# A change to a kernel

A Trainium2 kernel in Tile. Each change is traced through the code before it is run; then its result is given, and at the end why.

## The inputs

From the reference program:

~~~python
D_MODEL = 1024
BATCH = 1
SEQ = 2048
DEPTH = 1
HEAD_DIM = 64
D_MIX = D_MODEL
RG_WIDTH = 3 * D_MIX // 8
HG_WIDTH = 3 * D_MIX // 8
SC_WIDTH = D_MIX - RG_WIDTH - HG_WIDTH
RG_HEADS = RG_WIDTH // HEAD_DIM
HG_HEADS = HG_WIDTH // HEAD_DIM
RG_CONV = 4
SC_CONV = 3
FFN_CONV = 3
RG_C = 8.0
HG_CHUNK = 64
D_FF = 2816
PLE_DIM = 256
EPS = 1e-6
PROJ_SIZES = [RG_WIDTH, RG_WIDTH,
              HG_WIDTH, HG_WIDTH, HG_WIDTH, HG_WIDTH,
              SC_WIDTH, SC_WIDTH, SC_WIDTH]
N_PROJ = sum(PROJ_SIZES)
PROJ_SPLITS = [int(s) for s in np.cumsum(PROJ_SIZES)[:-1]]
kernel_name = 'hymba_style_rglru_hgrn2_shortconv_hybrid'
_drawn_inputs = setup_inputs
def setup_inputs(seed: int = 0) -> dict:
    key = jax.random.key(seed)
    ks = jax.random.split(key, 24)
    n = jax.random.normal
    f32 = jnp.float32
    u = jax.random.uniform(ks[10], (DEPTH, RG_WIDTH), f32, 0.9, 0.999)
    a0 = u ** (1.0 / RG_C)
    rg_lambda = jnp.log(a0) - jnp.log1p(-a0)
    return {
        'x': n(ks[0], (BATCH, SEQ, D_MODEL), f32),
        'p': n(ks[1], (DEPTH, BATCH, SEQ, PLE_DIM), f32),
        'norm_mix_gain': 1.0 + 0.02 * n(ks[2], (DEPTH, D_MODEL), f32),
        'w_in': n(ks[3], (DEPTH, D_MODEL, N_PROJ), f32) * D_MODEL ** -0.5,
        'rg_conv_w': n(ks[4], (DEPTH, RG_CONV, RG_WIDTH), f32) * RG_CONV ** -0.5,
        'rg_conv_b': 0.01 * n(ks[5], (DEPTH, RG_WIDTH), f32),
        'rg_w_r': n(ks[6], (DEPTH, RG_HEADS, HEAD_DIM, HEAD_DIM), f32) * HEAD_DIM ** -0.5,
        'rg_b_r': 0.01 * n(ks[7], (DEPTH, RG_HEADS, HEAD_DIM), f32),
        'rg_w_i': n(ks[8], (DEPTH, RG_HEADS, HEAD_DIM, HEAD_DIM), f32) * HEAD_DIM ** -0.5,
        'rg_b_i': 0.01 * n(ks[9], (DEPTH, RG_HEADS, HEAD_DIM), f32),
        'rg_lambda': rg_lambda,
        'hg_lower_bounds': 0.1 * n(ks[11], (DEPTH, HG_WIDTH), f32),
        'sc_conv_w': n(ks[12], (DEPTH, SC_CONV, SC_WIDTH), f32) * SC_CONV ** -0.5,
        'mix_out_gain': 1.0 + 0.02 * n(ks[13], (DEPTH, D_MIX), f32),
        'w_out': n(ks[14], (DEPTH, D_MIX, D_MODEL), f32) * D_MIX ** -0.5,
        'norm_ffn_gain': 1.0 + 0.02 * n(ks[15], (DEPTH, D_MODEL), f32),
        'ffn_w_up': n(ks[16], (DEPTH, D_MODEL, 2 * D_FF), f32) * D_MODEL ** -0.5,
        'ffn_conv_w': n(ks[17], (DEPTH, FFN_CONV, 2 * D_FF), f32) * FFN_CONV ** -0.5,
        'ffn_w_down': n(ks[18], (DEPTH, D_FF, D_MODEL), f32) * D_FF ** -0.5,
        'ple_w_proj': n(ks[19], (DEPTH, PLE_DIM, D_MODEL), f32) * PLE_DIM ** -0.5,
        'ple_w_gate': n(ks[20], (DEPTH, D_MODEL, D_MODEL), f32) * D_MODEL ** -0.5,
        'final_norm_gain': 1.0 + 0.02 * n(ks[21], (D_MODEL,), f32),
    }
def setup_inputs(seed=0):
    import zlib
    import numpy as np
    out = dict(_drawn_inputs(seed))
    spreads = {}
    factors = {'rg_b_r': 23.712,
     'rg_b_i': 8.0,
     'mix_out_gain': 4.031,
     'norm_ffn_gain': 5.063,
     'final_norm_gain': 7.536}
    for name, (base, spread) in spreads.items():
        noise = np.random.default_rng([zlib.crc32(name.encode()), seed]).standard_normal(out[name].shape)
        drawn = base * np.exp(spread * noise) if base else spread * noise
        out[name] = __import__('jax').numpy.asarray(drawn.astype(out[name].dtype))
    for name, factor in factors.items():
        out[name] = (out[name] * factor).astype(out[name].dtype)
    return out
~~~

## The kernel

This version passes the check below.

~~~python
from contextlib import ExitStack
import numpy as np
import concourse.bass as bass
import concourse.tile as tile
from concourse import mybir
from concourse._compat import with_exitstack
F32 = mybir.dt.float32
F32R = mybir.dt.float32r
I32 = mybir.dt.int32
AF = mybir.ActivationFunctionType
ALU = mybir.AluOpType
AX = mybir.AxisListType
P = 128
SEQ = 2048
NH = 2
TH = SEQ // NH
CH = 512
NC = TH // CH
D = 1024
KD = D // P
DFF = 2816
NJ = DFF // P
PLE = 256
NP = PLE // P
EPS = 1e-6
C = 64
NL = 6
KQ = KD // 2
VCOLS = [("g1", 8), ("g2", 8), ("g3", 8), ("gm", 8), ("rcw", 12), ("rcb", 3), ("rbr", 3), ("rbi", 3),
         ("lam", 3), ("hlb", 3), ("scw", 6), ("fcw", 132)]
VOFF = {}
NV = 0
for _n, _w in VCOLS:
    VOFF[_n] = NV
    NV += _w
KIDENT, KONES, KBLK = 0, 128, 129
NK = 257
@with_exitstack
def trunk(ctx, tc, xT, pT, w_in, w_out, w_up, w_down, w_pp, w_pg, wr_bd, wi_bd, vecs, consts, masks, out):
    nc = tc.nc
    cp = ctx.enter_context(tc.tile_pool(name="cp", bufs=1))
    wp = ctx.enter_context(tc.tile_pool(name="wp", bufs=3))
    bp = ctx.enter_context(tc.tile_pool(name="bp", bufs=40))
    dp = ctx.enter_context(tc.tile_pool(name="dp", bufs=1, space=bass.MemoryType.DRAM))
    sp = ctx.enter_context(tc.tile_pool(name="sp", bufs=4))
    mm = ctx.enter_context(tc.tile_pool(name="mm", bufs=2, space=bass.MemoryType.PSUM))
    sm = ctx.enter_context(tc.tile_pool(name="sm", bufs=4, space=bass.MemoryType.PSUM))
    ACT = nc.scalar.activation
    TT = nc.vector.tensor_tensor
    TS = nc.vector.tensor_scalar
    STT = nc.vector.scalar_tensor_tensor
    MUL, ADD, SUB = ALU.mult, ALU.add, ALU.subtract
    MM = nc.tensor.matmul
    uid = [0]
    last_split = [None, None]
    def nm(s):
        uid[0] += 1
        return f"{s}_{uid[0]}"
    def t4(name="t4", dt=F32):
        return bp.tile([P, TH], dt, tag="b", name=nm(name))
    def split_chunk(src, name, eng=None):
        t = t4(name, F32R)
        split(t[:, :CH], t[:, CH:], src, eng)
        return t
    def t2(name="t2"):
        return sp.tile([P, CH], F32, tag="t2", name=nm(name))
    def ps2(name="ps2"):
        return mm.tile([P, TH], F32, tag="mm", name=nm(name))
    def ps1(n=CH, name="ps1"):
        return sm.tile([P, n], F32, tag="sm", name=nm(name))
    def cks(c):
        return slice(c * CH, (c + 1) * CH)
    pools = {}
    def ftile(name, dt=F32):
        return pools["ff"].tile([P, TH], dt, tag="ff", name=nm(name))
    GROUPS = [[j, j + 1] for j in range(0, NJ, 2)]
    FIRST = 2
    def ple_chunks(last):
        return [(0, CH), (CH, CH // 2), (CH + CH // 2, CH // 2)] if last else [(0, CH), (CH, CH)]
    def kc(w):
        return w.rearrange("p k c -> p (k c)")
    def raw_w(src):
        raw = wp.tile([P, D], F32, tag="wr", name=nm("wr"))
        dst = raw if len(src.shape) == 2 else raw.rearrange("p (a b) -> p a b", b=src.shape[2])
        nc.sync.dma_start(dst, src)
        return raw
    def whole(src, tile_of):
        raw = raw_w(src)
        hi, lo = tile_of("wh", F32R), tile_of("wl", F32R)
        split(hi, lo, raw)
        return hi, lo
    raws = {}
    QS = [slice(0, CH), slice(CH, D)]
    def raw_pair(ab):
        raw = wp.tile([P, D], F32, tag="wr", name=nm("wr"))
        for sl, src in zip(QS, ab):
            nc.sync.dma_start(raw[:, sl], src)
        return raw
    def quarter(j, i, k):
        return kc(w_up[i * NJ + j])[:, QS[k]]
    def raw_q(src):
        raw = pools["ff"].tile([P, CH], F32, tag="q", name=nm("q"), bufs=3)
        dst = raw if len(src.shape) == 2 else raw.rearrange("p (a b) -> p a b", b=src.shape[2])
        nc.sync.dma_start(dst, src)
        return raw
    def one(src):
        t = t4("wt", F32R)
        split(t[:, :CH], t[:, CH:], src)
        return t
    def sums(*key):
        raws[key] = pools["ff"].tile([P, D], F32, tag="s", name=nm("s"), bufs=1)
        return raws[key]
    def up_jobs(hf, j):
        a, b, s = (hf, j, 0), (hf, j, 1), (hf, j, 2)
        def load0():
            raws[a] = raw_pair((quarter(j, 0, 0), quarter(j, 1, 0)))
        def load1():
            raws[b] = raw_pair((quarter(j, 1, 1), quarter(j, 0, 1)))
        def s1():
            t = sums(*s)
            TT(t[:, QS[0]], raws[a][:, QS[1]], raws[b][:, QS[0]], op=ADD)
            TT(t[:, QS[1]], t[:, QS[0]], raws[a][:, QS[0]], op=SUB)
            return one(t[:, QS[0]])
        def s4():
            t = raws[s]
            TT(t[:, QS[0]], raws[b][:, QS[1]], t[:, QS[1]], op=SUB)
            return one(t[:, QS[0]])
        def s3():
            t = raws[s]
            TT(t[:, QS[1]], raws[a][:, QS[0]], raws[a][:, QS[1]], op=SUB)
            return one(t[:, QS[1]])
        if j < FIRST:
            return [(("f", hf, j, 0), load0, lambda: one(raws[a][:, QS[0]])),
                    (("f", hf, j, 1), None, lambda: one(raws[a][:, QS[1]])),
                    (("f", hf, j, 2), load1, lambda: one(raws[b][:, QS[1]])),
                    (("f", hf, j, 3), None, lambda: one(raws[b][:, QS[0]]))]
        return [((1, hf, j), load0, lambda: one(raws[a][:, QS[0]])),
                ((5, hf, j), load1, s1),
                ((6, hf, j), None, lambda: one(raws[s][:, QS[1]])),
                ((2, hf, j), None, lambda: one(raws[b][:, QS[1]])),
                ((3, hf, j), None, s4),
                ((7, hf, j), None, s3)]
    def last_job(hf, j):
        def load():
            raws[hf, j, 3] = raw_q(quarter(j, 1, 1))
        return (4, hf, j), load, lambda: one(raws[hf, j, 3])
    def down_jobs(hf, gi):
        js = GROUPS[gi]
        per = 4 // len(js)
        jobs = []
        for i in range(KD // per):
            def load(i=i):
                src = w_down[i * per : (i + 1) * per, :, js[0] : js[-1] + 1, :].rearrange("m p j c -> p m (j c)")
                raws[hf, gi, "d", i] = raw_q(src)
            jobs.append((("d", hf, gi, i), load, lambda i=i: one(raws[hf, gi, "d", i])))
        return jobs
    IN_UNITS = [9, 6, 12, 15, 10, 7, 13, 16, 11, 8, 14, 0, 3, 1, 4, 2, 5, 20, 22, 18, 21, 23, 19, 17]
    wlist = []
    for hf in range(NH):
        wlist += [(("in", hf, m), lambda m=m: whole(kc(w_in[m]), t4)) for m in IN_UNITS]
        wlist += [(("out", hf, c, m), lambda m=m: whole(kc(w_out[m]), t4)) for c in range(NC) for m in range(KD)]
        firsts = [up_jobs(hf, j) for j in range(FIRST)]
        wlist += [job for i in (0, 2) for jobs in firsts for job in jobs[i : i + 2]]
        for j in range(FIRST, NJ):
            jobs = up_jobs(hf, j)
            if j > FIRST:
                jobs.insert(2, last_job(hf, j - 1))
            wlist += jobs
            if j % 2 == 0 and j < NJ - 2:
                wlist += down_jobs(hf, j // 2 - 1)
        wlist.append(last_job(hf, NJ - 1))
        for gi in range(len(GROUPS) - 2, len(GROUPS)):
            wlist += down_jobs(hf, gi)
        wlist += [(("pg", hf, t, m), lambda m=m: whole(kc(w_pg[m]), t4)) for t in range(len(ple_chunks(hf == NH - 1))) for m in range(KD)]
    wlist = [job if len(job) == 3 else (job[0], None, job[1]) for job in wlist]
    wat = {job[0]: i for i, job in enumerate(wlist)}
    wmade = {}
    wpos = [0, 0]
    def w_upto(n):
        while wpos[1] < min(n, len(wlist)):
            key, _, make = wlist[wpos[1]]
            while wpos[0] <= wpos[1]:
                load = wlist[wpos[0]][1]
                wpos[0] += 1
                if load:
                    load()
            wpos[1] += 1
            wmade[key] = make()
    def w_get(*key, ahead=2, loads=0):
        n = wat[key] + 1 + ahead
        w_upto(n)
        while wpos[0] < min(n + loads, len(wlist)):
            load = wlist[wpos[0]][1]
            wpos[0] += 1
            if load:
                load()
        return wmade.pop(key)
    def w_mlp(*key):
        return w_get(*key, ahead=3, loads=3)
    def split(hi, lo, src, eng=None):
        i = ACT(hi, src, AF.Copy)
        last_split[:] = i, (eng or nc.vector).tensor_tensor(lo, src, hi.bitcast(F32), op=SUB)
    def wsl(w, k):
        return w[0][:, k * P : (k + 1) * P], w[1][:, k * P : (k + 1) * P]
    def mm3(ps, wk, rk, start, stop, **kw):
        MM(ps, wk[0], rk[0], start=start, stop=False, **kw)
        MM(ps, wk[0], rk[1], start=False, stop=False, **kw)
        MM(ps, wk[1], rk[0], start=False, stop=stop, **kw)
    def hsl(t):
        return t[:, :CH], t[:, CH:]
    def proj_gen(ps, w, hs, order=None, k0=0, k1=KD):
        order = order or list(range(KD))
        for i in range(k0, k1):
            k = order[i]
            mm3(ps, wsl(w, k), hsl(hs[k]), i == 0, i == len(order) - 1)
            yield
    def run(g):
        for _ in g:
            pass
    kt = cp.tile([P, KBLK], F32, name="kt")
    ident = kt[:, KIDENT : KIDENT + P]
    onecol = kt[:, KONES : KONES + 1]
    blk = cp.tile([P, P], F32R, name="blk")
    vt = cp.tile([P, NV], F32, name="vt")
    def vec(name, i):
        o = VOFF[name] + i
        return vt[:, o : o + 1]
    epsc = cp.tile([P, 1], F32, name="epsc")
    class Norm:
        def __init__(self):
            self.acc = None
        def add(self, src, eng=None, big=False):
            n = src.shape[-1]
            sq = (t4("sq") if big else t2("sq"))[:, :n]
            ACT(sq, src, AF.Square)
            if self.acc is not None:
                (eng or nc.vector).tensor_tensor(self.acc, self.acc, sq, op=ADD)
            else:
                self.acc = sq
        def rstd(self):
            n = self.acc.shape[-1] // P
            pm = ps1(n, "pm")
            for t in range(n):
                MM(pm[:, t : t + 1], self.acc[:, t * P : (t + 1) * P], onecol, start=True, stop=True)
            v = sp.tile([P, 16], F32, tag="tiny", name=nm("v"), bufs=4)
            m, r, s, u = (v[:, 4 * i : 4 * i + n] for i in range(4))
            TS(m, pm, 1.0 / D, EPS, op0=MUL, op1=ADD)
            ACT(s, m, AF.Sqrt)
            nc.vector.reciprocal(r, s)
            TT(u, r, r, op=MUL)
            TT(u, u, m, op=MUL)
            TS(u, u, -0.5, 1.5, op0=MUL, op1=ADD)
            TT(r, r, u, op=MUL)
            self.r = r
        def bcast(self):
            n = self.r.shape[-1]
            pr = ps1(n * P, name="pr")
            for t in range(n):
                MM(pr[:, t * P : (t + 1) * P], self.r[:, t : t + 1].to_broadcast([P, P]), ident, start=True, stop=True)
            return pr
    def head_norm(y, gain, scale=1.0):
        sq = [t2("sqh") for _ in range(NC)]
        parts = []
        for c in range(NC):
            ACT(sq[c], y[:, cks(c)], AF.Square, scale=scale)
            parts.append(split_chunk(sq[c], "sqp"))
        yield
        yield
        for c in range(NC):
            pm = head_sum(parts[c], "pmh")
            ACT(sq[c], pm, AF.Ln, bias=epsc)
        for c in range(NC):
            ACT(sq[c], sq[c], AF.Exp, scale=-0.5)
            STT(y[:, cks(c)], y[:, cks(c)], gain, sq[c], op0=MUL, op1=MUL)
    def head_sum(parts, name):
        ps = ps1(name=name)
        MM(ps, blk, parts[:, :CH], start=True, stop=False)
        MM(ps, blk, parts[:, CH:], start=False, stop=True)
        return ps
    ms = cp.tile([P, 64], F32, name="ms")
    nc.vector.memset(ms, 0.0)
    lam = vt[:, VOFF["lam"] : VOFF["lam"] + 3]
    c_neg, c_y, c_s, c_s2, c_p, nc8, pc8 = (ms[:, 3 * i : 3 * i + 3] for i in range(7))
    lbw, lbs, hlb, hom = (ms[:, 24 + 3 * i : 27 + 3 * i] for i in range(4))
    g8 = ms[:, 40:43]
    def derived():
        TS(c_neg, lam, -1.0, None, op0=MUL)
        TT(c_y, lam, c_neg, op=ALU.min)
        ACT(c_y, c_y, AF.Exp)
        hl = vt[:, VOFF["hlb"] : VOFF["hlb"] + 3]
        TT(lbw, hl, hl, op=SUB)
        ACT(lbw, lbw, AF.Exp)
        nc.vector.reciprocal(lbs, lbw)
        TT(lbw, lbw, lbs, op=MUL)
        TT(hlb, lbw, lbw, op=SUB)
        TS(hom, hlb, -1.0, 1.0, op0=MUL, op1=ADD)
        TS(c_s, c_y, 2.0, None, op0=ADD)
        nc.vector.reciprocal(c_s2, c_s)
        TT(c_s, c_y, c_s2, op=MUL)
        TT(c_s2, c_s, c_s, op=MUL)
        nc.vector.memset(c_p, 1.0 / 17)
        for i in (15, 13, 11, 9, 7, 5, 3, 1):
            TT(c_p, c_p, c_s2, op=MUL)
            TS(c_p, c_p, 1.0 / i, None, op0=ADD)
        TT(c_p, c_p, c_s, op=MUL)
        TS(c_neg, c_neg, 0.0, None, op0=ALU.max)
        STT(c_p, c_p, 2.0, c_neg, op0=MUL, op1=ADD)
        TS(pc8, c_p, 8.0, None, op0=MUL)
        TS(nc8, c_p, -8.0, None, op0=MUL)
        TS(g8, vt[:, VOFF["gm"] + 3 : VOFF["gm"] + 6], 0.125, None, op0=MUL)
    utail = cp.tile([P, 3, 3], F32, name="utail")
    ctail = cp.tile([P, 2, 2], F32, name="ctail")
    ftail = cp.tile([P, 2 * NJ, 2], F32, name="ftail")
    hcar = cp.tile([P, 3], F32, name="hcar")
    scar = cp.tile([P, 3, C], F32, name="scar")
    def conv(dst, src, taps, bias, tail, first, last):
        n = len(taps)
        if bias is None:
            ACT(dst, src, AF.Copy, scale=taps[0])
        else:
            ACT(dst, src, AF.Identity, scale=taps[0], bias=bias)
        for d in range(1, n):
            STT(dst[:, d:TH], src[:, 0 : TH - d], taps[d], dst[:, d:TH], op0=MUL, op1=ADD)
            if not first:
                STT(dst[:, 0:d], tail[:, n - 1 - d : n - 1], taps[d], dst[:, 0:d], op0=MUL, op1=ADD)
        if not last:
            nc.vector.tensor_copy(tail, src[:, TH - n + 1 : TH])
    def h_apply(dst, xs, gain, pr, pool=()):
        for k in range(KD):
            s = t2("hx")
            STT(s, xs[k], vec(gain, k), pr, op0=MUL, op1=MUL)
            dst[k] = split_chunk(s, "h", nc.gpsimd if k in pool else None)
            yield
    def h_raw(dst, xs, gain, ks):
        for k in ks:
            t = dst[k] = t4("h", F32R)
            ACT(t[:, :CH], xs[k], AF.Copy, scale=vec(gain, k))
            STT(t[:, CH:], xs[k], vec(gain, k), t[:, :CH].bitcast(F32), op0=MUL, op1=SUB)
    def stats_stream(hf, c):
        n = Norm()
        for k in range(KD):
            s = t2("xs")
            nc.gpsimd.dma_start(s, xT[k, :, hf * TH + c * CH : hf * TH + (c + 1) * CH])
            n.add(s)
        n.rstd()
        return n
    nc.vector.memset(epsc, EPS)
    warm = cp.tile([P, 1], F32, name="warm")
    ACT(warm, epsc, AF.Sqrt)
    h = [[None] * KD for _ in range(NC)]
    x0 = [[], []]
    def x_load(xs, hf, c, eng):
        t0 = hf * TH + c * CH
        for k in range(0, KD, 2):
            t = t4("xl")
            eng.dma_start(t.rearrange("p (k t) -> p k t", k=2), xT[k : k + 2, :, t0 : t0 + CH].rearrange("k p t -> p k t"))
            xs += [t[:, :CH], t[:, CH:]]
    nc.sync.dma_start(vt, vecs)
    w_upto(1)
    x_load(x0[0], 0, 0, nc.sync)
    w_upto(2)
    x_load(x0[1], 0, 1, nc.sync)
    nc.sync.dma_start(kt, consts[:, :KBLK])
    norms = [Norm(), Norm()]
    for c in range(NC):
        h_raw(h[c], x0[c], "g1", range(KD))
    nc.vector.memset(hcar, 0.0)
    nc.vector.memset(scar, 0.0)
    for hf in range(NH):
        first, last = hf == 0, hf == NH - 1
        T0 = hf * TH
        mx = tc.alloc_tile_pool(name=f"mx{hf}", bufs=1)
        accs, qzs = [], []
        for i in range(NC):
            t = mx.tile([P, 8, P], F32, name=nm("acc"))
            nc.gpsimd.memset(t, 0.0)
            accs.append(t)
        for i in range(2):
            t = mx.tile([P, 8, 2, C], F32, name=nm("qz"))
            nc.gpsimd.memset(t, 0.0)
            qzs.append(t)
        y = [None] * KD
        z = {}
        rgw = mx.tile([P, 2, 2, 3, P], F32R, name=nm("rgw"))
        mk = mx.tile([P, NL - 1, C], I32, name=nm("mk"))
        def mixer_consts():
            nc.scalar.dma_start(mk, masks)
            for i, src in enumerate((wr_bd, wi_bd)):
                t = t4("rgw")[:, : 3 * P].rearrange("p (a b) -> p a b", b=P)
                nc.scalar.dma_start(t, src)
                split(rgw[:, i, 0], rgw[:, i, 1], t)
        def hg_f(j, ps):
            f, K = t4("f"), t4("K")
            ACT(f, ps, AF.Sigmoid)
            TS(f, f, hom[:, j : j + 1], hlb[:, j : j + 1], op0=MUL, op1=ADD)
            TS(K, f, -1.0, 1.0, op0=MUL, op1=ADD)
            T = t4("T")
            tl = [f]
            o = 0
            for l in range(NL):
                n = TH >> (l + 1)
                src = tl[-1].rearrange("p (n two) -> p n two", two=2)
                dst = T[:, o : o + n]
                TT(dst, src[:, :, 0], src[:, :, 1], op=MUL)
                tl.append(dst)
                o += n
            z["K", j], z["T", j] = K, tl
        def hg_q(j, ps):
            Q, dv = t4("Q"), t4("dv")
            ACT(Q, ps, AF.Silu)
            K, f = z["K", j], z["T", j][0]
            TT(dv, Q, K, op=MUL)
            TT(Q, Q, f, op=MUL)
            parts = [split_chunk(dv[:, cks(c)], "dp") for c in range(NC)]
            Kv, Qv, Fv = (t.rearrange("p (n two) -> p n two", two=2) for t in (K, Q, f))
            e = t2("l0")
            TT(e, Qv[:, :, 1], Kv[:, :, 0], op=MUL)
            parts.append(split_chunk(e, "lp"))
            TT(Qv[:, :, 1], Qv[:, :, 1], Fv[:, :, 0], op=MUL)
            TT(Kv[:, :, 0], Kv[:, :, 0], Fv[:, :, 1], op=MUL)
            z["Q", j], z["dv", j], z["dp", j] = Q, dv, parts
        def hg_v(j, ps):
            v = t4("v")
            ACT(v, ps, AF.Copy)
            z["v", j] = v
        def hg_g(j, ps):
            sg = t4("sg")
            ACT(sg, ps, AF.Silu)
            z["sg", j] = sg
            if y[3 + j] is not None:
                TT(y[3 + j], y[3 + j], sg, op=MUL)
        def rg_u(j, ps):
            u = t4("u")
            conv(u, ps, [vec("rcw", j * 4 + 3 - d) for d in range(4)], vec("rcb", j), utail[:, j, :], first, last)
            z["u", j] = u
            z["up", j] = [split_chunk(u[:, cks(c)], "up") for c in range(NC)]
        def rg_g(j, ps):
            g = t4("ge")
            ACT(g, ps, AF.Gelu_apprx_tanh)
            z["ge", j] = g
        def sc_c(j, ps):
            cc = t4("cc")
            ACT(cc, ps, AF.Copy)
            z["cc", j] = cc
        def sc_v(j, ps):
            cc, yt = z["cc", j], t4("ysc")
            TT(cc, cc, ps, op=MUL)
            conv(yt, cc, [vec("scw", j * 3 + 2 - d) for d in range(3)], None, ctail[:, j, :], first, last)
            z["y", j] = yt
        def sc_b(j, ps):
            TT(z["y", j], z["y", j], ps, op=MUL)
        EVAC = [(9, hg_f), (6, hg_q), (12, hg_v), (15, hg_g), (0, rg_u), (3, rg_g), (20, sc_c), (22, sc_v), (18, sc_b)]
        def evac(m, ps):
            if first:
                t = t4("zr")
                TT(t, ps, rn[0], op=MUL)
                ps = t
            for b0, fn in EVAC:
                if b0 <= m < b0 + (3 if b0 < 18 else 2):
                    fn(m - b0, ps)
        done = [0]
        def gemm():
            ws, pss = [w_get("in", hf, m) for m in IN_UNITS[:2]], [ps2("pz"), ps2("pz")]
            for c in range(NC):
                for i in range(2):
                    yield from proj_gen(pss[i][:, cks(c)], ws[i], h[c])
                    if c == NC - 1:
                        evac(IN_UNITS[i], pss[i])
                        done[0] += 1
            for m in IN_UNITS[2:]:
                w, ps = w_get("in", hf, m), ps2("pz")
                for c in range(NC):
                    yield from proj_gen(ps[:, cks(c)], w, h[c])
                evac(m, ps)
                done[0] += 1
        G = gemm()
        def fill(n):
            for _ in range(n):
                if next(G, 1) == 1:
                    return
        def fill_to(units):
            while done[0] < units and next(G, 1) is None:
                pass
        def weave(chain, units, steps):
            quanta = (units - done[0]) * NC * KD
            i = 0
            for _ in chain:
                i += 1
                fill(max(0, round(quanta * i / steps) - round(quanta * (i - 1) / steps)))
            fill_to(units)
        def hg_chain(j):
            K, Q, dv, v, tl = (z[n, j] for n in ("K", "Q", "dv", "v", "T"))
            parts = z["dp", j]
            Vv, Dv = (t.rearrange("p (n two) -> p n two", two=2) for t in (v, dv))
            e = t2("l0")
            for c in range(NC):
                pd = head_sum(parts[c], "pd")
                STT(dv[:, cks(c)], v[:, cks(c)], 64.0, pd, op0=MUL, op1=MUL)
            pd = head_sum(parts[NC], "pd")
            STT(e, Vv[:, :, 0], 64.0, pd, op0=MUL, op1=MUL)
            TT(Dv[:, :, 1], Dv[:, :, 1], e, op=ADD)
            for l in range(1, NL):
                hb = 1 << l
                n = TH // (2 * hb)
                qz = qzs[l % 2]
                Kv = K.rearrange("p (n two h) -> p n two h", two=2, h=hb)
                Qv = Q.rearrange("p (n two h) -> p n two h", two=2, h=hb)
                Tv = tl[l].rearrange("p (n two) -> p n two", two=2)
                for hd in range(2):
                    rows = slice(hd * C, (hd + 1) * C)
                    ACT(qz[rows, :, hd, :].rearrange("p a (n h) -> p a n h", h=hb),
                        Q[rows, :].rearrange("p (a n two h) -> p a n two h", a=8, two=2, h=hb)[:, :, :, 1, :], AF.Copy)
                TT(Qv[:, :, 1, :], Qv[:, :, 1, :], Tv[:, :, 0:1].to_broadcast([P, n, hb]), op=MUL)
                yield
                pls = []
                for c in range(NC):
                    pl = ps1(name="pl")
                    for t in range(4):
                        tk = c * CH + t * P
                        MM(pl[:, t * P : (t + 1) * P], K[:, tk : tk + P], qz[:, c * 4 + t].rearrange("p a b -> p (a b)"),
                           start=True, stop=True)
                    pls.append(pl)
                TT(Kv[:, :, 0, :], Kv[:, :, 0, :], Tv[:, :, 1:2].to_broadcast([P, n, hb]), op=MUL)
                for c in range(NC):
                    av = accs[c].rearrange("p a (n two h) -> p a n two h", two=2, h=hb)[:, :, :, 1, :]
                    mv = mk[:, l - 1, :].rearrange("p (n h) -> p n h", h=hb)[:, None, :, :].to_broadcast([P, 8, C // hb, hb])
                    nc.vector.copy_predicated(av, mv, pls[c].rearrange("p (a n h) -> p a n h", a=8, h=hb))
            yield
            prevS = scar[:, j, :]
            for c in range(NC):
                vT, kT = t2("vT"), t2("kT")
                for src, dst in ((v, vT), (K, kT)):
                    pt = ps1(name="pt")
                    for t in range(4):
                        tk = c * CH + t * P
                        nc.tensor.transpose(pt[:, t * P : (t + 1) * P], src[:, tk : tk + P], ident)
                    ACT(dst, pt, AF.Copy)
                yield
                pu = [ps1(4 * C, "pu"), ps1(4 * C, "pu")]
                for n in range(8):
                    t, rows = n // 2, slice((n % 2) * C, (n % 2) * C + C)
                    for hd in range(2):
                        cols = slice(t * P + hd * C, t * P + (hd + 1) * C)
                        MM(pu[n % 2][hd * C : (hd + 1) * C, t * C : (t + 1) * C], kT[rows, cols], vT[rows, cols],
                           start=True, stop=True)
                S = mx.tile([P, 8, C], F32, tag="S", name=nm("S"), bufs=2)
                Sin = []
                for n in range(8):
                    Sin.append(prevS)
                    STT(S[:, n, :], prevS, tl[NL][:, c * 8 + n : c * 8 + n + 1],
                        pu[n % 2][:, (n // 2) * C : (n // 2 + 1) * C], op0=MUL, op1=ADD)
                    prevS = S[:, n, :]
                pi = ps1(name="pi")
                for t in range(4):
                    for hd in range(2):
                        MM(pi[hd * C : (hd + 1) * C, t * P : (t + 1) * P], vT[:, t * P + hd * C : t * P + (hd + 1) * C],
                           accs[c][:, t * 2 + hd, :], start=True, stop=True)
                TT(dv[:, cks(c)], dv[:, cks(c)], pi, op=ADD)
                yield
                po = ps1(name="po")
                for n in range(8):
                    for hd in range(2):
                        rows = slice(hd * C, (hd + 1) * C)
                        MM(po[rows, n * C : (n + 1) * C], Sin[n][rows, :],
                           Q[rows, c * CH + n * C : c * CH + (n + 1) * C], start=True, stop=True)
                TT(dv[:, cks(c)], dv[:, cks(c)], po, op=ADD)
            if not last:
                nc.vector.tensor_copy(scar[:, j, :], prevS)
            yield from head_norm(dv, g8[:, j : j + 1], 0.125)
            if ("sg", j) in z:
                TT(dv, dv, z["sg", j], op=MUL)
            y[3 + j] = dv
        def rg_chain(j):
            u = z["u", j]
            parts = z["up", j]
            gates = [t4("r"), t4("ig")]
            for c in range(NC):
                for gi, bname in ((0, "rbr"), (1, "rbi")):
                    pg = ps1(name="pg")
                    mm3(pg, (rgw[:, gi, 0, j], rgw[:, gi, 1, j]), hsl(parts[c]), True, True)
                    ACT(gates[gi][:, cks(c)], pg, AF.Sigmoid, bias=vec(bname, j))
            r, ig = gates
            a = t4("a")
            ACT(a, r, AF.Exp, scale=nc8[:, j : j + 1])
            ACT(r, r, AF.Tanh, scale=pc8[:, j : j + 1])
            TT(u, u, ig, op=MUL)
            yield
            ACT(ig, a, AF.Square)
            STT(r, ig, 1.0, r, op0=ADD, op1=MUL)
            ACT(r, r, AF.Sqrt)
            TT(u, u, r, op=MUL)
            nc.vector.tensor_tensor_scan(u, a, u, 0.0 if first else hcar[:, j : j + 1], op0=MUL, op1=ADD)
            if not last:
                nc.vector.tensor_copy(hcar[:, j : j + 1], u[:, TH - 1 : TH])
            TT(u, u, z["ge", j], op=MUL)
            yield
            yield from head_norm(u, vec("gm", j))
            y[j] = u
        def sc_chain(j):
            yield
            yield from head_norm(z["y", j], vec("gm", 6 + j))
            y[6 + j] = z["y", j]
        order = [3, 4, 0, 1, 2, 6, 7, 5]
        ys = [[None] * KD for _ in range(NC)]
        def ysplit(k):
            for c in range(NC):
                ys[c][k] = split_chunk(y[k][:, cks(c)], "ys")
        if first:
            rn = [t4("rn")]
            fill(KD)
            for c in range(NC):
                for k in range(KD):
                    norms[c].add(x0[c][k], None, True)
                norms[c].rstd()
                fill(6)
                ACT(rn[0][:, cks(c)], norms[c].bcast(), AF.Copy)
            with tc.issue_after(last_split[0].ins), tc.issue_after(last_split[1].ins):
                derived()
            t = t4("blk")[:, :P]
            nc.scalar.dma_start(t, consts[:, KBLK:])
            ACT(blk, t, AF.Copy)
        mixer_consts()
        fill_to(4)
        weave(hg_chain(0), 8, 13)
        weave(hg_chain(1), 11, 13)
        weave(hg_chain(2), 15, 13)
        weave(rg_chain(0), 17, 4)
        weave(rg_chain(1), 19, 4)
        weave(rg_chain(2), 21, 4)
        weave(sc_chain(0), 23, 3)
        for k in order[:6]:
            ysplit(k)
        weave(sc_chain(1), 24, 3)
        ysplit(7)
        mx.release()
        pools["ff"] = ff = tc.alloc_tile_pool(name=f"ff{hf}", bufs=6)
        x = [None] * KD
        xd = [dp.tile([P, TH], F32, name=nm("xd")) for _ in range(KD)]
        def out_evac(c, m, ps, n):
            xr = t2("xr")
            nc.gpsimd.dma_start(xr, xT[m, :, T0 + c * CH : T0 + (c + 1) * CH])
            if c == 0:
                x[m] = t4("x")
            TT(x[m][:, cks(c)], xr, ps, op=ADD)
            n.add(x[m][:, cks(c)])
            if c == NC - 1:
                nc.gpsimd.dma_start(xd[m], x[m])
        X = {i: [None] * KQ for i in range(1, 8)}
        h0, h1 = [], []
        def hx(dst, k, c, pr):
            STT(dst, x[k][:, cks(c)], vec("g2", k), pr, op0=MUL, op1=MUL)
        def h2_first(pr):
            for i in range(KQ):
                t = t4("h0")
                h0.extend([t[:, :CH], t[:, CH:]])
            for k in range(KD):
                hx(h0[k], k, 0, pr)
                X[1 if k < KQ else 2][k % KQ] = split_chunk(h0[k], "h")
                yield
        def h2_second(pr):
            for i in range(KQ):
                t = t4("h1")
                h1.extend([t[:, :CH], t[:, CH:]])
            for q in range(KQ):
                hx(h1[q], q, 1, pr)
                TT(h0[q], h1[q], h0[q], op=SUB)
                X[5][q] = split_chunk(h0[q], "h")
            yield
            for q in range(KQ):
                hx(h1[KQ + q], KQ + q, 1, pr)
                X[3][q] = split_chunk(h1[KQ + q], "h")
            yield
            for q in range(KQ):
                TT(h0[q], h1[KQ + q], h0[q], op=SUB)
                X[6][q] = split_chunk(h0[q], "h")
            yield
            for q in range(KQ):
                TT(h1[q], h1[KQ + q], h1[q], op=SUB)
                X[7][q] = split_chunk(h1[q], "h")
            yield
            for q in range(KQ):
                TT(h0[KQ + q], h0[KQ + q], h0[q], op=SUB)
                X[4][q] = split_chunk(h0[KQ + q], "h")
        norms = [Norm(), Norm()]
        happ = iter(())
        for c in range(NC):
            for m0 in range(0, KD, 2):
                ps = ps2("po2")
                pr2 = [ps[:, cks(0)], ps[:, cks(1)]]
                if c == 0 and m0 == 0:
                    ws = [w_get("out", hf, c, m) for m in range(2)]
                    for i in range(2):
                        run(proj_gen(pr2[i], ws[i], ys[c], order, 0, 6))
                    for i in range(2):
                        run(proj_gen(pr2[i], ws[i], ys[c], order, 6, 7))
                    ysplit(5)
                    for i in range(2):
                        run(proj_gen(pr2[i], ws[i], ys[c], order, 7, 8))
                        out_evac(c, m0 + i, pr2[i], norms[c])
                else:
                    for i in range(2):
                        g = proj_gen(pr2[i], w_get("out", hf, c, m0 + i), ys[c], order)
                        for q, _ in enumerate(g):
                            if q % 4 == 1:
                                next(happ, None)
                        out_evac(c, m0 + i, pr2[i], norms[c])
                        if c == 1 and m0 == 0:
                            if i == 0:
                                norms[0].rstd()
                            else:
                                happ = h2_first(norms[0].bcast())
        run(happ)
        acts = {}
        def prod(ps, w, xs_, start, stop):
            for q in range(KQ):
                mm3(ps, wsl(hsl(w), q), hsl(xs_[q]), start and q == 0, stop and q == KQ - 1, skip_group_check=True)
        C0, C1 = cks(0), cks(1)
        def conv_gu(m, zt):
            t = ftile("gu")
            conv(t, zt, [vec("fcw", m * 3 + 2 - d) for d in range(3)], None, ftail[:, m, :], first, last)
            return t
        zs, post = {}, {}
        def g_conv(j):
            zs[j, "g"] = conv_gu(j, zs[j, 0])
        def g_silu(j):
            g = zs[j, "g"]
            ACT(g, g, AF.Silu)
        def u_conv(j):
            zs[j, "u"] = conv_gu(NJ + j, zs[j, 1])
        def gu_mul(j):
            g = zs[j, "g"]
            TT(g, g, zs[j, "u"], op=MUL)
        def gu_split(j):
            hi, lo = t4("ahi", F32R), t4("alo", F32R)
            split(hi, lo, zs[j, "g"])
            acts[j] = (hi, lo)
        def up_first():
            pairs = range(FIRST)
            w = {}
            sums0 = [[ps1(name="pa"), ps1(name="pa")], None]
            for j in pairs:
                zs[j, 0], zs[j, 1] = ftile("zg"), ftile("zu")
            for j in pairs:
                if j:
                    t = ps2("pbc")
                    sums0[j] = [t[:, C0], t[:, C1]]
                for i in range(2):
                    w[j, i] = w_get("f", hf, j, i)
                    prod(sums0[j][i], w[j, i], X[1], True, False)
                    ACT(zs[j, i][:, C1], sums0[j][i], AF.Copy)
                    if j == 0 and i == 0:
                        norms[1].rstd()
                    if j == 0 and i == 1:
                        h2 = h2_second(norms[1].bcast())
                        next(h2)
            for j in pairs:
                for i in range(2):
                    w[j, 2 + i] = w_get("f", hf, j, 2 + i, ahead=min(2, 3 - 2 * j - i))
                    prod(sums0[j][i], w[j, 2 + i], X[2], False, True)
                    ACT(zs[j, i][:, C0], sums0[j][i], AF.Copy)
                next(h2)
            sums1 = []
            for j in pairs:
                t = ps2("pbc")
                sums1.append([t[:, C0], t[:, C1]])
                for i in range(2):
                    prod(sums1[j][i], w[j, i], X[5], True, False)
            next(h2)
            for j in pairs:
                for i in range(2):
                    prod(sums1[j][i], w[j, 2 + i], X[3], False, True)
                    TT(zs[j, i][:, C1], zs[j, i][:, C1], sums1[j][i], op=ADD)
                if j == 0:
                    g_conv(0)
                    u_conv(0)
                    g_silu(0)
                    gu_mul(0)
                    gu_split(0)
                    run(h2)
                else:
                    g_conv(1)
        banks = {}
        def last_prod(j):
            A, zu = banks.pop(j), zs[j, 1]
            prod(A, w_mlp(4, hf, j), X[4], False, True)
            ACT(zu[:, C0], A, AF.Copy)
        def up(j):
            A, B = ps1(name="pa"), ps1(name="pb")
            banks[j] = A
            zg, zu = zs[j, 0], zs[j, 1] = ftile("zg"), ftile("zu")
            prod(A, w_mlp(1, hf, j), X[1], True, False)
            ACT(zg[:, C0], A, AF.Copy)
            if j % 2 == 0 or j == NJ - 1:
                g_silu(j - 1)
            prod(B, w_mlp(5, hf, j), X[5], True, False)
            ACT(zu[:, C1], B, AF.Copy)
            if j > FIRST:
                last_prod(j - 1)
            u_conv(j - 1)
            prod(A, w_mlp(6, hf, j), X[6], False, False)
            ACT(zg[:, C1], A, AF.Copy)
            gu_mul(j - 1)
            Cc = ps1(name="pc")
            prod(Cc, w_mlp(2, hf, j), X[2], True, True)
            TT(zg[:, C0], zg[:, C0], Cc, op=ADD)
            gu_split(j - 1)
            prod(B, w_mlp(3, hf, j), X[3], False, True)
            TT(zg[:, C1], zg[:, C1], B, op=ADD)
            prod(A, w_mlp(7, hf, j), X[7], False, False)
            TT(zu[:, C1], zu[:, C1], A, op=ADD)
            g_conv(j)
        xs = [[None] * KD for _ in range(NC)]
        def xsplit(c, k):
            xs[c][k] = split_chunk(x[k][:, cks(c)], "xs")
        def down_pair(gi, todo):
            js = GROUPS[gi]
            for m in range(KD):
                if m % 2 == 0:
                    w = w_mlp("d", hf, gi, m // 2)
                ps = ps2("pdn")
                for c in range(NC):
                    for i, j in enumerate(js):
                        mm3(ps[:, cks(c)], wsl(hsl(w), m % 2 * 2 + i), [a[:, cks(c)] for a in acts[j]], i == 0, i == 1)
                st = t4("st")
                ACT(st, ps, AF.Copy)
                nc.gpsimd.dma_start(xd[m], st, accum_op=ADD)
                if m == 0:
                    todo()
        def down_last(gi, todo=None):
            js = GROUPS[gi]
            final = gi == len(GROUPS) - 1
            def tile(m, c, w):
                ps = ps1(name="pdn")
                for i, j in enumerate(js):
                    mm3(ps, wsl(hsl(w), m % 2 * 2 + i), [a[:, cks(c)] for a in acts[j]], i == 0, i == 1)
                TT(x[m][:, cks(c)], x[m][:, cks(c)], ps, op=ADD)
            if not final:
                for m in range(KD):
                    if m % 2 == 0:
                        w = w_mlp("d", hf, gi, m // 2)
                    for c in range(NC):
                        tile(m, c, w)
                    if todo:
                        next(todo, None)
                return
            w = [w_mlp("d", hf, gi, i) for i in range(KD // 2)]
            for c in range(NC):
                for m in range(KD):
                    tile(m, c, w[m // 2])
                    xsplit(c, m)
        def stats_steps():
            for c in range(NC):
                n = Norm()
                for k in range(KD):
                    s = t2("xs")
                    nc.sync.dma_start(s, xT[k, :, T0 + TH + c * CH : T0 + TH + (c + 1) * CH])
                    n.add(s)
                    yield
                n.rstd()
                nstats.append(n)
        up_first()
        nstats = []
        stats = iter(()) if last else stats_steps()
        for j in range(FIRST, NJ):
            up(j)
            next(stats, None)
            if j % 2 == 0 and j < NJ - 2:
                down_pair(j // 2 - 1, lambda: g_silu(j))
        run(stats)
        j = NJ - 1
        for m in range(KD):
            x[m] = t4("x")
            nc.gpsimd.dma_start(x[m], xd[m])
        def last_steps():
            g_silu(j)
            yield
            u_conv(j)
            yield
            yield
            gu_mul(j)
            yield
            gu_split(j)
        last_prod(j)
        down_last(len(GROUPS) - 2, last_steps())
        down_last(len(GROUPS) - 1)
        ff.release()
        pl = tc.alloc_tile_pool(name=f"pl{hf}", bufs=1)
        pws = []
        for i in range(2):
            raw = wp.tile([P, D], F32, tag="wr", name=nm("wr"))
            hi, lo = (pl.tile([P, D], F32R, name=nm("pw")) for _ in range(2))
            nc.sync.dma_start(raw.rearrange("p (m a) -> p m a", m=4), w_pp[4 * i : 4 * i + 4].rearrange("m p k c -> p m (k c)"))
            split(hi, lo, raw)
            pws.append((hi, lo))
        def finish(sl, n, big):
            pr = n.bcast()
            w = sl.stop - sl.start
            for m in range(KD):
                s = (t4("o") if big else pl.tile([P, CH], F32, tag="o", name=nm("o"), bufs=2))[:, :w]
                STT(s, x[m][:, sl], vec("g3", m), pr, op0=MUL, op1=MUL)
                nc.sync.dma_start(out[m, :, T0 + sl.start : T0 + sl.stop], s)
                yield
        hn = [[None] * KD for _ in range(NC)]
        todo = iter(())
        before = None
        chunks = ple_chunks(last)
        for ci, (t0, n) in enumerate(chunks):
            c, o = t0 // CH, t0 % CH
            sl = slice(t0, t0 + n)
            raw, phi, plo = t4("pr"), t4("ph", F32R), t4("pl", F32R)
            nc.sync.dma_start(raw[:, : NP * n].rearrange("p (k t) -> p k t", k=NP),
                              pT[:, :, T0 + t0 : T0 + t0 + n].rearrange("k p t -> p k t"))
            split(phi[:, : NP * n], plo[:, : NP * n], raw[:, : NP * n])
            if ci == 1 and not last:
                xn = [[], []]
                for i in range(NC):
                    x_load(xn[i], hf + 1, i, nc.gpsimd)
                h0 = h_apply(hn[0], xn[0], "g1", nstats[0].bcast(), (1, 3, 5, 7))
            norm = Norm()
            for m in range(KD):
                pp = ps1(n, name="pp")
                for k in range(NP):
                    wk = [a[:, ((m % 4) * NP + k) * P : ((m % 4) * NP + k + 1) * P] for a in pws[m // 4]]
                    mm3(pp, wk, (phi[:, k * n : (k + 1) * n], plo[:, k * n : (k + 1) * n]), k == 0, k == NP - 1)
                ps = ps2("pgt")[:, :n]
                w = w_get("pg", hf, ci, m)
                for k in range(KD):
                    t = xs[c][k]
                    mm3(ps, wsl(w, k), (t[:, o : o + n], t[:, CH + o : CH + o + n]), k == 0, k == KD - 1)
                    if k % 4 == 1:
                        next(todo, None)
                g = t2("g")[:, :n]
                ACT(g, ps, AF.Sigmoid)
                TT(g, g, pp, op=MUL)
                TT(x[m][:, sl], x[m][:, sl], g, op=ADD)
                norm.add(x[m][:, sl])
                if ci and m == (1 if n < CH else 0):
                    before[1].rstd()
                if ci and m == (3 if n < CH else 1):
                    run(todo)
                    todo = finish(*before, last and ci > 1)
                    if not last:
                        todo = zip(todo, h0)
            before = (sl, norm)
        run(todo)
        if not last:
            run(h_apply(hn[1], xn[1], "g1", nstats[1].bcast(), (1, 3, 5, 7)))
        before[1].rstd()
        run(finish(*before, last))
        pl.release()
        h = hn
def _tiles(w, nk):
    k, m = w.shape
    return np.ascontiguousarray(w.reshape(nk, P, m // P, P).transpose(2, 1, 0, 3))
def _cols(v):
    return v.reshape(-1, P).T
def _consts():
    k = np.zeros((P, NK), np.float32)
    k[:, KIDENT : KIDENT + P] = np.eye(P)
    k[:, KONES] = 1.0
    for i in range(2):
        k[i * 64 : i * 64 + 64, KBLK + i * 64 : KBLK + i * 64 + 64] = 1.0 / 64
    s = np.arange(P)[:, None]
    mk = np.zeros((P, NL - 1, C), np.int32)
    for l in range(1, NL):
        hb = 1 << l
        i = np.arange(C)[None, :]
        t = (i // hb) * 2 * hb + hb + i % hb
        mk[:, l - 1, :] = (s // (2 * hb) == t // (2 * hb)) & (s % (2 * hb) < hb)
    return k, mk
def kernel(**inputs):
    import concourse.bacc as _bacc
    from concourse.bass_utils import run_bass_kernel_spmd as _run
    a = {k: np.asarray(v) for k, v in inputs.items()}
    def blockdiag(w):
        o = np.zeros((P, 3, P), np.float32)
        for i in range(6):
            r = (i % 2) * 64
            o[r : r + 64, i // 2, r : r + 64] = w[0, i]
        return o
    def taps(w):
        n, c = w.shape
        return w.reshape(n, c // P, P).transpose(2, 1, 0).reshape(P, -1)
    parts = {
        "g1": _cols(a["norm_mix_gain"][0]), "g2": _cols(a["norm_ffn_gain"][0]), "g3": _cols(a["final_norm_gain"]),
        "gm": _cols(a["mix_out_gain"][0]), "rcw": taps(a["rg_conv_w"][0]), "rcb": _cols(a["rg_conv_b"][0]),
        "rbr": _cols(a["rg_b_r"][0].reshape(-1)), "rbi": _cols(a["rg_b_i"][0].reshape(-1)),
        "lam": _cols(a["rg_lambda"][0]), "hlb": _cols(a["hg_lower_bounds"][0]), "scw": taps(a["sc_conv_w"][0]),
        "fcw": taps(a["ffn_conv_w"][0]),
    }
    consts, masks = _consts()
    arrs = [
        ("xT", np.ascontiguousarray(a["x"][0].T).reshape(KD, P, SEQ)),
        ("pT", np.ascontiguousarray(a["p"][0, 0].T).reshape(NP, P, SEQ)),
        ("w_in", _tiles(a["w_in"][0], KD)),
        ("w_out", _tiles(a["w_out"][0], KD)),
        ("w_up", _tiles(a["ffn_w_up"][0], KD)),
        ("w_down", _tiles(a["ffn_w_down"][0], NJ)),
        ("w_pp", _tiles(a["ple_w_proj"][0], NP)),
        ("w_pg", _tiles(a["ple_w_gate"][0], KD)),
        ("wr_bd", blockdiag(a["rg_w_r"])),
        ("wi_bd", blockdiag(a["rg_w_i"])),
        ("vecs", np.ascontiguousarray(np.concatenate([parts[n] for n, _ in VCOLS], 1))),
        ("consts", consts),
        ("masks", masks),
    ]
    nc = _bacc.Bacc("TRN2", target_bir_lowering=False, num_devices=1, dynamic_dma_scratch_size=1024)
    arrays, args = {}, []
    for n, v in arrs:
        arrays["in_" + n] = v
        args.append(nc.dram_tensor("in_" + n, v.shape, mybir.dt.from_np(v.dtype), kind="ExternalInput").ap())
    args.append(nc.dram_tensor("out_y", (KD, P, SEQ), F32, kind="ExternalOutput").ap())
    with tile.TileContext(nc) as tc:
        trunk(tc, *args)
    r = _run(nc, [arrays], core_ids=[0])
    o = r.results[0]["out_y"]
    return np.ascontiguousarray(o.reshape(D, SEQ).T).reshape(1, SEQ, D)
~~~

## The check

Each version is built for the chip and then run in the instruction-level simulator with its race detector on. The run must end, and the outputs must be finite and agree with the reference within bounds. A version can fail by a data race, a semaphore race, a deadlock, NaN or inf, wrong values, a read of memory that it has not written, or a refusal by the build. The simulator fills memory that was never written with NaN and refuses most reads of bytes that still belong to an earlier tile. Tile gives a tile its slot at its first write; tiles of one tag take their slots in the order in which the code first writes them, while other ready work may be reordered; a deadlock over slots is found when the kernel is built.

## Change 1, to the kernel above

~~~diff
--- before.py
+++ after.py
@@ -362,8 +362,9 @@
     x_load(x0[1], 0, 1, nc.sync)
     nc.sync.dma_start(kt, consts[:, :KBLK])
     norms = [Norm(), Norm()]
-    for c in range(NC):
-        h_raw(h[c], x0[c], "g1", range(KD))
+    h_raw(h[0], x0[0], "g1", range(KD))
+    w_upto(3)
+    h_raw(h[1], x0[1], "g1", range(KD))
     nc.vector.memset(hcar, 0.0)
     nc.vector.memset(scar, 0.0)
     for hf in range(NH):
@@ -453,25 +454,32 @@
         def evac(m, ps):
             if first:
                 t = t4("zr")
-                TT(t, ps, rn[0], op=MUL)
+                for c in range(NC):
+                    TT(t[:, cks(c)], ps[c], rn[:, cks(c)], op=MUL)
                 ps = t
             for b0, fn in EVAC:
                 if b0 <= m < b0 + (3 if b0 < 18 else 2):
                     fn(m - b0, ps)
         done = [0]
         def gemm():
-            ws, pss = [w_get("in", hf, m) for m in IN_UNITS[:2]], [ps2("pz"), ps2("pz")]
-            for c in range(NC):
-                for i in range(2):
-                    yield from proj_gen(pss[i][:, cks(c)], ws[i], h[c])
-                    if c == NC - 1:
-                        evac(IN_UNITS[i], pss[i])
-                        done[0] += 1
-            for m in IN_UNITS[2:]:
+            n = 0
+            if first:
+                n = 3
+                ws = [w_get("in", hf, m, ahead=1) for m in IN_UNITS[:n]]
+                pss = [ps2("pz"), ps2("pz")]
+                pss = [[t[:, cks(c)] for c in range(NC)] for t in pss] + [[ps1(name="pz"), ps1(name="pz")]]
+                for c in range(NC):
+                    for i in range(n):
+                        yield from proj_gen(pss[i][c], ws[i], h[c])
+                        if c == NC - 1 and i:
+                            for u in ([0, 1] if i == 1 else [i]):
+                                evac(IN_UNITS[u], pss[u])
+                                done[0] += 1
+            for m in IN_UNITS[n:]:
                 w, ps = w_get("in", hf, m), ps2("pz")
                 for c in range(NC):
                     yield from proj_gen(ps[:, cks(c)], w, h[c])
-                evac(m, ps)
+                evac(m, [ps[:, cks(c)] for c in range(NC)] if first else ps)
                 done[0] += 1
         G = gemm()
         def fill(n):
@@ -606,14 +614,16 @@
             for c in range(NC):
                 ys[c][k] = split_chunk(y[k][:, cks(c)], "ys")
         if first:
-            rn = [t4("rn")]
-            fill(KD)
+            rn = t4("rn")
+            fill(2)
             for c in range(NC):
                 for k in range(KD):
                     norms[c].add(x0[c][k], None, True)
+            for c, q in enumerate((23, 7)):
+                fill(q)
                 norms[c].rstd()
-                fill(6)
-                ACT(rn[0][:, cks(c)], norms[c].bcast(), AF.Copy)
+                fill(3)
+                ACT(rn[:, cks(c)], norms[c].bcast(), AF.Copy)
             with tc.issue_after(last_split[0].ins), tc.issue_after(last_split[1].ins):
                 derived()
             t = t4("blk")[:, :P]
~~~

### Trace

1. The diff, hunk by hunk.
   - Prologue: the `h_raw` loop is unrolled, with `w_upto(3)` placed between its two calls. It touches tag "wr" (3 slots), tag "b" (40 slots of 4 KiB) and `wmade`.
   - `evac`: one `[P, 1024]` multiply becomes two of `[P, 512]`. In the first half `ps` is now a list of slices. `rn` is a tile, no longer a list.
   - `gemm`: in the first half three units are interleaved over `c`, two in tag "mm" and the third in two tiles of tag "sm". The old two-unit interleave disappears for both halves.
   - `if first` block: `rn = t4("rn")`, `fill(2)`, all squares first, then `fill(23)`/`fill(7)` before each `rstd` and `fill(3)` before each `bcast`.

2. Prologue. Is the third raw tile obtainable there? Tag "wr" holds 3 tiles: units 0 and 1 took two by `w_upto(1)` and `w_upto(2)`, so unit 2 takes the third without waiting. Its DMA sits on the sync queue behind `kt`, and its split makes 2 "b" tiles. `h[1]`'s `h_raw` takes no data from it. Unit 3's raw tile needs unit 0's slot, which that unit's split releases; the split waits only for its own DMA. No cycle.

3. Tag "b" at its fullest. First writes in code order: unit 0 (2), `x0[0]` (4), unit 1 (2), `x0[1]` (4), `h[0]` (8), unit 2 (2), `h[1]` (8), which is 30. The first `next(G)` runs `w_get("in", hf, m, ahead=1)` for three units: n = 0+1+1 = 2, then 3, then 4. So unit 3 is made there: 32. The old code with ahead=2 over two units also ended at 4.
   - Squares: `norms[c].add(x0[c][k], None, True)` allocates a "b" tile each time. Both accumulators now live together, so 34 plus one transient, and 5 slots remain. Each transient frees after its add, and each `x0` tile frees after its two squares and its `h_raw` reads. `rn` gets a slot only at its first ACT, later still. 40 is not exceeded by anything that cannot be released.

4. Quanta against `rn`. Could `evac` read `rn` before it is written? Each `proj_gen` yields 8 times. The prologue runs: c=0 units 0, 1, 2 (quanta 1–8, 9–16, 17–24), c=1 unit 0 (25–32), unit 1 (33–40), unit 2 (41–48). The first `evac` runs when the generator is resumed past quantum 40. The fills total 2+23 = 25, +3 = 28, +7 = 35, +3 = 38. `rn[:, cks(0)]` is written at 28 and `rn[:, cks(1)]` at 38. `fill_to(4)` then resumes, after `derived()` and `mixer_consts()`, so `rn`, `hom` and `hlb` have been written in program order before `hg_f` reads them. The margin is two quanta, enough because it is counted when the kernel is traced, not timed.

5. The evacuation conditions. `if c == NC - 1 and i`: at c=1, i=0 nothing; at i=1 units 0 and 1; at i=2 unit 2. So `done` goes 2, then 3. The order is 9 (`hg_f`), 6 (`hg_q`), 12 (`hg_v`): `z["K", 0]` and `z["T", 0]` exist before `hg_q` reads them. `IN_UNITS[n:]` with n = 3 continues with unit 15, making done = 4, so `fill_to(4)` and the later `weave` targets keep their meaning. No unit is skipped or repeated, and each `wmade.pop(key)` happens once.

6. PSUM. "mm" has 2 tiles of 2 banks and "sm" 4 of one bank, all 8 banks. Unit 0 and unit 1 hold both "mm" tiles until they are evacuated.
   - "sm" first writes: `pz[0]` at quantum 17, `pm` of c=0 after 25, `pr` after 28, `pm` of c=1 after 35, `pr` after 38, `pz[1]` at 41. `pz[0]` holds one slot throughout. The other three serve `pm`, `pr`, `pm`; the second `pr` takes the first `pm`'s slot, freed by its `TS(m, pm, ...)`. `pz[1]` takes one freed by the first `pr`'s ACT or the second `pm`'s TS. None of those readers waits on `pz[1]`. The python call order differs (both `pz` tiles are requested first), but a slot is given at first write.
   - Is the matmul order itself cyclic? Quantum 25 needs `h[1][0]`, and `pm` needs an accumulator; both come from DMA, ACT and VectorE work with no use of later matmuls. Unit 3's bank needs `evac` of unit 0, which needs `rn`, whose matmuls were issued before it. It closes.

7. Accumulation groups. Do six open groups harm each other? The Trainium skill's PSUM page says that a starting matmul clears written bits over the whole 2 KiB bank of the quadrants it writes. Each group here is 512 fp32 = 2048 bytes, one bank to itself: `t[:, cks(c)]` of an "mm" tile, or a whole "sm" tile. The `pm` and `pr` matmuls start in their own banks. So no bits are shared; `i == 0` starts and `i == len(order) - 1` stops each group exactly once.

8. Operands. `TT(t[:, cks(c)], ps[c], rn[:, cks(c)], op=MUL)` has shapes `[P, 512]` throughout, one input in PSUM and one in SBUF. The same page allows a VectorE instruction one PSUM tensor input, and the output is SBUF. Both halves of `zr` are written before `fn(m - b0, ps)` reads it as one `[P, 1024]` tile. Later units pass `[ps[:, cks(c)] for c in range(NC)] if first else ps`: a list in half 0, and the plain tile in half 1, where `evac` skips the multiply. The stale form `rn[0]` occurs nowhere else.

9. Tag "b" after the prologue. Around the first evacuations: `h` 16, units 1–3 at most 6, `rn` 1, `f`/`K`/`T` 3, then `zr`, `Q`, `dv` and three part tiles: 32. `w_get` for unit 15 (n = 3+1+2 = 6) adds 4, with `v` and `sg` on top, while spent weights go back. Except for the order of units 0 and 1, this is the ordinary steady sequence.

10. `last_split` at `issue_after`. No `split` runs between the generator's last prologue `w_get` and quantum 40, so it names unit 3's split pair. `derived()` is held behind it; that split needs raw data only, never `hom` or `nc8`. No cycle.

11. Norm state. `self.r` for each norm lies in a "tiny" slot (4 available, 2 used), read by `bcast` after 3 more quanta. `rstd` of c=0 now follows the squares of c=1, but `self.acc` is a separate tile per `Norm`, so no sum mixes.

12. Second half. n = 0: units 0 and 1 run one after the other with ahead=2, `h = hn` being complete in program order. `w_get` reads ahead less at its first call than the old pair did, so slot pressure falls.

13. Weighing: no fault was met. The riskiest new access is the first `evac`'s read of `rn`, closed by fills summing to 38 < 40. Next is the third unit in "sm", closed by the releases in step 6. The forecast is that the check is met.

Verdict before the run: it passes the check (chance of passing: 93 in 100).

### Result

The version passed the check. It also gave the right result on a Trainium2 chip.

## Why change 1 passed

A near version read memory that it had not written, or went out of bounds:

~~~text
RuntimeError: Attempt to read data for sbuf tensor rn_40_188 (id: 56) accessed memory that's uninitialized
~~~

From that version to this one:

~~~diff
--- before.py
+++ after.py
@@ -472,7 +472,8 @@
                     for i in range(n):
                         yield from proj_gen(pss[i][c], ws[i], h[c])
-                        if c == NC - 1:
-                            evac(IN_UNITS[i], pss[i])
-                            done[0] += 1
+                        if c == NC - 1 and i:
+                            for u in ([0, 1] if i == 1 else [i]):
+                                evac(IN_UNITS[u], pss[u])
+                                done[0] += 1
             for m in IN_UNITS[n:]:
                 w, ps = w_get("in", hf, m), ps2("pz")
@@ -619,10 +620,9 @@
                 for k in range(KD):
                     norms[c].add(x0[c][k], None, True)
-            fill(24)
-            for c in range(NC):
+            for c, q in enumerate((23, 7)):
+                fill(q)
                 norms[c].rstd()
                 fill(3)
                 ACT(rn[:, cks(c)], norms[c].bcast(), AF.Copy)
-                fill(1)
             with tc.issue_after(last_split[0].ins), tc.issue_after(last_split[1].ins):
                 derived()
~~~

The easiest place to break is `TT(t[:, cks(c)], ps[c], rn[:, cks(c)], op=MUL)` in `evac`: it reads both halves of `rn`, while the code writes them between counted `fill` calls. Each `next(G, 1)` yields one quantum, 8 per unit per `c`.

In this version the fills are 2 + 23 + 3 = 28 before `rn[:, cks(0)]` is written and + 7 + 3 = 38 before `rn[:, cks(1)]`. With `if c == NC - 1 and i`, the first evacuation waits for unit 9 and unit 6 (i = 0 and 1), so it is traced at the 41st `next`. Both halves are written by then.

The near version evacuated unit 9 as soon as `c == NC - 1` held, at the 33rd `next`. Its fills were 2 + 24 + 3 = 29 to the first write, then 1 + 3 = 33 before the second. The 33rd call came just before the second ACT, so `evac` was traced ahead of it. The message names `rn_40_188` as uninitialized, likely its second half.

The `and i` line decides: 38 fills would also exceed 32 without it. With it, 34 near-version fills would have sufficed (not run). The rule comes from the code, since a read is ordered only after writes already traced, and from the message.

The trace in hindsight. Step 4 decided it: fills sum to 38 and the first `evac` comes past quantum 40, at the 41st `next`, a true margin of two. Step 5 rightly found that `and i` holds back unit 9.

Step 7 counts too many in "six open groups" for the order of the code: `proj_gen` calls are traced one after another, so in that order at most one `pz` group is open at a time, beside `pm` and `pr` matmuls that start and stop at once. Its one-bank argument stands. The other counts checked hold: 30, 32 and 34 "b" tiles, `wat` + 1 + 1 = 4.

The result settles the doubts about slots in steps 3, 6 and 9 for the built schedule; the build found no cycle. The chip run gave the right result.

To carry over. When a change moves the first use of a tile inside a generator driven by counted fills, count the `next` calls before each write of the tile and the call that first reads it, including the one that resumes past the last yield.
